# A change to a kernel

A Trainium2 kernel in raw Bass. Each change is traced through the code before it is run; then its result is given, and at the end why.

## The inputs

From the reference program:

~~~python
D_MODEL = 1024
BATCH = 1
SEQ = 256
DEPTH = 1
N_META = 16
CHUNK = 128
PAD = CHUNK - N_META
CONF_WIDTH = D_MODEL
CONF_KERNEL = 31
SSM_INNER = 2 * D_MODEL
SSM_HEAD_DIM = 64
SSM_HEADS = SSM_INNER // SSM_HEAD_DIM
SSM_GROUPS = 4
SSM_STATE = 128
SSM_CONV = 7
XBC_WIDTH = SSM_INNER + 2 * SSM_GROUPS * SSM_STATE
N_BRANCHES = 2
N_EXPERTS = 16
CAPACITY_FACTOR = 2
EXPERT_FF = 2 * D_MODEL
OFF_CONF = 0
OFF_Z = OFF_CONF + 2 * CONF_WIDTH
OFF_XBC = OFF_Z + SSM_INNER
OFF_DT = OFF_XBC + XBC_WIDTH
OFF_GATE = OFF_DT + 2 * SSM_HEADS
IN_WIDTH = OFF_GATE + N_BRANCHES * D_MODEL
EPS = 1e-6
GLA_HEADS = 4
GLA_DK = 64
GLA_DV = 128
GLA_GATE_RANK = 16
GLA_GATE_TEMP = 16.0
GLA_CHUNK = 64
SWA_HEADS = 8
SWA_KV_HEADS = 2
SWA_HEAD_DIM = 64
SWA_WINDOW = 128
SWA_BLOCK = 128
PEER_HEADS = 8
PEER_N_KEYS = 128
PEER_N_EXPERTS = PEER_N_KEYS * PEER_N_KEYS
PEER_QUERY_DIM = 256
PEER_TOPK = 16
PEER_TOKEN_BLOCK = 128
RMS_EPS = 1e-6
GLA_QK_WIDTH = GLA_HEADS * GLA_DK
def setup_inputs(seed=0):
    out = dict(first_inputs(seed))
    for name, value in second_inputs(seed + 1).items():
        if name != "x":
            out[name + "_2"] = value
    return out
def setup_inputs(seed=0):
    import zlib
    import numpy as np
    out = dict(_drawn_inputs(seed))
    spreads = {}
    factors = {'b_conf_dw': 3.736,
     'conf_ln_g': 6.147,
     'conf_ln_b': 6.094,
     'b_ssm_conv': 3.054,
     'ssm_d': 6.537,
     'w_ssm_norm': 4.605,
     'w_norm_ffn': 3.852,
     'norm1_g_2': 7.273,
     'norm2_g_2': 64.0,
     'b_gla_alpha_2': 8.0,
     'gla_norm_g_2': 24.645,
     'swa_sinks_2': 40.28,
     'swa_norm_g_2': 64.0,
     'final_g_2': 8.111}
    for name, (base, spread) in spreads.items():
        noise = np.random.default_rng([zlib.crc32(name.encode()), seed]).standard_normal(out[name].shape)
        drawn = base * np.exp(spread * noise) if base else spread * noise
        out[name] = __import__('jax').numpy.asarray(drawn.astype(out[name].dtype))
    for name, factor in factors.items():
        out[name] = (out[name] * factor).astype(out[name].dtype)
    return out
~~~

## The kernel

This version passes the check below. Parts that the changes do not touch are left out, as marked.

~~~python
from contextlib import ExitStack
import concourse.bass as bass
from concourse import mybir
P = 128
F32 = mybir.dt.float32
F32R = mybir.dt.float32r
U32 = mybir.dt.uint32
ACT = mybir.ActivationFunctionType
ALU = mybir.AluOpType
AX_X = mybir.AxisListType.X
D = 1024
KT = D // P
SEQ = 256
# ... lines 14 to 167 left out
def in_projection(nc, s):
    w = s.w
    BANKS = 4
# ... lines 171 to 204 left out
    with nc.Block() as block:
# ... lines 206 to 209 left out
        def _(pe):
            for i, (kind, m, unit, c) in enumerate(tiles):
                for at, ready, src, bank, done in ((SUM_AT, conf_done, s.conf, 4, summed), (VAR_AT, squared, squares, 5, var)):
                    if (kind, m) == at:
# ... lines 214 to 218 left out
                if i >= BANKS:
                    pe.wait_ge(evacuated, i - BANKS + 1)
                bank = s.ps[:, i % BANKS, :]
# ... lines 222 to 232 left out
        def _(act):
# ... lines 234 to 237 left out
            for i, (kind, m, unit, c) in enumerate(tiles):
# ... lines 239 to 251 left out
                src = s.ps[:, i % BANKS, 0:T]
                if kind == "a":
                    ins = act.activation(s.cpad[:, m, CONF_PAD:CONF_PAD + T], src, ACT.Copy)
# ... lines 255 to 258 left out
                elif kind == "x":
                    ins = act.activation(s.xpad[:, m, SSM_PAD:SSM_PAD + T], src, ACT.Copy)
# ... lines 261 to 266 left out
                else:
                    for j, (t0, n) in enumerate(TT):
                        ins = act.activation(s.dt_raw[0:n, j, :], s.ps[0:n, i % BANKS, j * 64:j * 64 + 64], ACT.Copy)
# ... lines 270 to 326 left out
SCANS = (FWD, BWD)
SCAN_COLS = [sum(n for _, n, _ in scan) for scan in SCANS]
DECAYS = 4
def ssd_prepare(nc, s):
# ... lines 331 to 353 left out
    with nc.Block() as block:
        @block.vector
        def _(dve):
# ... lines 357 to 365 left out
            for g in range(GROUPS):
                dve.wait_ge(cb, 3 * (g + 1))
                for j, (t0, n) in enumerate(TT):
                    for scan, mask, off in ((FWD, s.upto, 0), (BWD, s.since, SCAN_COLS[0])):
                        c0, width, at = scan[j]
                        last = dve.tensor_tensor(s.cb[0:n, g, off + at:off + at + width],
# ... lines 372 to 378 left out
        def _(act):
            for j, (t0, n) in enumerate(TT):
                for q in range(IT // 4):
                    i = 4 * j + q
                    act.wait_ge(xt, i + 1)
                    act.activation(s.x_tok[0:n, j, 512 * q:512 * q + 512], s.ps[0:n, 5 + i % 3, :], ACT.Copy)\
# ... lines 385 to 415 left out
def ssd_scan(nc, s):
# ... lines 417 to 451 left out
    with nc.Block() as block:
# ... lines 453 to 456 left out
        def _(pe):
# ... lines 458 to 465 left out
            for i in range(PASSES):
                h, d = i // 2, i % 2
                for r, at in enumerate(ADA_PASSES):
                    if i in at:
                        ada_products(pe, r, at.index(i))
# ... lines 471 to 478 left out
                for j, (t0, n) in enumerate(TT):
                    c0, width, at = SCANS[d][j]
                    last = pe.matmul(out[:, c0:c0 + width], xd(i)[0:n, j, :], s.decays[i % DECAYS][0:n, at:at + width],
# ... lines 482 to 487 left out
        def _(act):
            def scale_x(i):
# ... lines 490 to 492 left out
                for j, (t0, n) in enumerate(TT):
                    last = act.activation(xd(i)[0:n, j, :], s.x_tok[0:n, j, 64 * h:64 * h + 64], ACT.Copy,
# ... lines 495 to 498 left out
            for i in range(PASSES):
                h, d = i // 2, i % 2
                if i in (at.stop + 3 for at in ADA_PASSES):
                    r = i // 22
                    act.wait_ge(ada_done, r + 1)
                    for j in range(4):
                        act.activation(s.modrow[32 * j:32 * j + 1, r, :], s.ps[32 * j:32 * j + 1, 6 + r % 2, :],
                                       ACT.Copy).then_inc(ada_row, 1)
# ... lines 507 to 524 left out
        def _(dve):
# ... lines 526 to 531 left out
            def exponents(i):
# ... lines 533 to 536 left out
                for j, (t0, n) in enumerate(TT):
                    c0, width, at = SCANS[d][j]
                    dve.tensor_scalar(s.decays[i % DECAYS][0:n, at:at + width], s.ps[0:n, i % ROWS, c0:c0 + width],
# ... lines 540 to 554 left out
def project(nc, s, name, units, tiles, src, n, evacuate):
    BANKS = 8
# ... lines 557 to 560 left out
    with nc.Block() as block:
# ... lines 562 to 565 left out
        def _(pe):
            for i, (unit, c, width) in enumerate(tiles):
                wt = s.w.wait(pe, unit)
                if i >= BANKS:
                    pe.wait_ge(out, i - BANKS + 1)
                for k in range(kt):
                    last = pe.matmul(s.ps[0:width, i % BANKS, 0:n], wt[:, k, c:c + width], src[:, k, :],
# ... lines 573 to 575 left out
        def _(dve):
            for i, (_, _, width) in enumerate(tiles):
                dve.wait_ge(tiled, i + 1)
                evacuate(dve, i, s.ps[0:width, i % BANKS, 0:n]).then_inc(out, 1)
# ... lines 580 to 598 left out
def route(nc, s):
# ... lines 600 to 605 left out
    with nc.Block() as block:
# ... lines 607 to 611 left out
        def _(pe):
# ... lines 613 to 645 left out
            for half in range(2):
                for m in range(KT):
                    i = KT * half + m
                    if i >= 3:
                        pe.wait_ge(gathered_out, i - 2)
                    for j, (t0, n) in enumerate(TT):
                        for part in (s.tok_hi, s.tok_lo):
                            last = pe.matmul(s.ps[:, 5 + i % 3, 0:SLOTS // 2], part[0:n, j, P * m:P * m + P],
                                             s.onehot[0:n, j, SLOTS // 2 * half:SLOTS // 2 * (half + 1)],
# ... lines 655 to 657 left out
        def _(act):
            for j, (t0, n) in enumerate(TT):
                for q in range(2):
                    i = 2 * j + q
                    act.wait_ge(tok, i + 1)
                    act.activation(s.tok_hi[0:n, j, 512 * q:512 * q + 512], s.ps[0:n, 5 + i % 3, :], ACT.Copy)\
# ... lines 664 to 666 left out
            for half in range(2):
                for m in range(KT):
                    i = KT * half + m
                    act.wait_ge(gathered, i + 1)
                    act.activation(s.picked[:, m, SLOTS // 2 * half:SLOTS // 2 * (half + 1)],
                                   s.ps[:, 5 + i % 3, 0:SLOTS // 2], ACT.Copy).then_inc(gathered_out, 1)
            act.wait_ge(gathered_out, 2 * KT)
        @block.vector
        def _(dve):
# ... lines 676 to 697 left out
            for r in range(ROUNDS):
                at = slice(8 * r, 8 * r + 8)
                link(dve.max(s.top[:, at], s.work[:, :]))
                link(dve.max_index(s.top_at[:, at], s.top[:, at], s.work[:, :]))
                if r + 1 < ROUNDS:
                    link(dve.match_replace(s.work[:, :], s.top[:, at], s.work[:, :], -1.0))
# ... lines 704 to 710 left out
            for j in range(3):
                for half in range(2):
                    last = dve.tensor_scalar(s.onehot[:, j, SLOTS // 2 * half:SLOTS // 2 * (half + 1)],
                                             s.ps[:, 3 + half, 0:SLOTS // 2], s.row[:, j:j + 1], None, ALU.is_equal)
# ... lines 715 to 730 left out
def experts(nc, s):
# ... lines 732 to 743 left out
    with nc.Block() as block:
# ... lines 745 to 764 left out
        def _(pe):
            for sem in (products, turned, down, scattered):
                pe.sem_inc(sem, FIRST)
            with pe.Fori(0, EXPERTS) as e:
# ... lines 769 to 777 left out
                for c in range(2):
# ... lines 779 to 784 left out
                    for j in range(2):
                        wd = arrived(pe, e, 8 + 2 * c + j).rearrange("p (q n) -> p q n", q=4)
                        for q in range(4):
                            for half in range(2):
                                last = pe.matmul(s.ps[HALF * half:HALF * half + CAP, 5, :],
                                                 s.hidden_t[:, c, q, HALF * j:HALF * j + CAP],
                                                 wd[:, q, 512 * half:512 * half + 512],
# ... lines 792 to 801 left out
        def _(act):
            with act.Fori(0, EXPERTS) as e:
# ... lines 804 to 809 left out
                act.activation(s.y[:, :], s.ps[0:PAIR, 5, :], ACT.Copy).then_inc(y_out, 1)
# ... lines 811 to 837 left out
QT = SEQ // P
SWA_HEADS = 8
def by_tokens(nc, s):
# ... lines 841 to 844 left out
    with nc.Block() as block:
# ... lines 846 to 849 left out
        def _(pe):
# ... lines 851 to 855 left out
            for j in range(QT):
# ... lines 857 to 862 left out
        def _(act):
            for j in range(QT):
                act.wait_ge(done, 2 * j + 1)
                act.activation(s.v_gla[:, j, :], s.ps[:, 2 * j, :], ACT.Copy)
                act.wait_ge(done, 2 * j + 2)
                act.activation(s.v_swa[:, j, :], s.ps[:, 2 * j + 1, 0:P], ACT.Copy).then_inc(out, 1)
            act.activation(s.r_gla[:, :, :], s.r_gla[:, :, :], ACT.Silu)
            act.wait_ge(out, QT)
# ... lines 871 to 879 left out
def linear_attention(nc, s):
    cum, names = s.cum, ("refs", "q_in", "q_exp", "q_out", "k_in", "k_exp", "k_out", "scores", "masked", "o", "o_copied",
                         "squared", "summed", "std", "done")
    refs, q_in, q_exp, q_out, k_in, k_exp, k_out, scores, masked, o_done, o_out, squared, summed, std, done = (
        s.sem(f"gla_{k}") for k in names)
    tiles = [(b, j) for b in range(GLA_BLOCKS) for j in range(QT) if GLA_BLOCK * (b + 1) > P * j]
    with nc.Block() as block:
        @block.vector
        def _(dve):
# ... lines 889 to 918 left out
            for h in range(GLA_HEADS):
                dve.wait_ge(scores, h + 1)
                dve.tensor_tensor(s.sc_gla[:, h, :, :], s.ps[:, h, :].rearrange("p (j t) -> p j t", j=QT),
# ... lines 922 to 931 left out
        def _(pool):
            pool.memset(s.causal[:, :, :], 1.0).then_inc(done, 1)
            pool.wait_ge(done, 1)
            pool.affine_select(out=s.causal[:, :, :], in_=s.causal[:, :, :], compare_op=ALU.is_ge, fill=0.0,
                               base=0, pattern=[[-P, QT], [1, SEQ]], channel_multiplier=-1).then_inc(done, 1)
        @block.scalar
        def _(act):
# ... lines 939 to 943 left out
            for h in range(GLA_HEADS):
                act.wait_ge(o_done, h + 1)
                act.activation(s.sq_gla[:, SEQ * h:SEQ * h + SEQ], s.ps[:, 4 + h % 2, 0:SEQ], ACT.Square).then_inc(squared, 1)
                act.activation(s.cat[:, h, :], s.ps[:, 4 + h % 2, 0:SEQ], ACT.Copy).then_inc(o_out, 1)
# ... lines 948 to 951 left out
        def _(pe):
            pe.wait_ge(refs, 1)
            pe.wait_ge(q_out, 1)
            for h in range(GLA_HEADS):
# ... lines 956 to 964 left out
                last.then_inc(scores, 1)
            for h in range(GLA_HEADS):
# ... lines 967 to 969 left out
                for j in range(QT):
                    last = pe.matmul(s.ps[:, 4 + h % 2, 0:SEQ], s.v_gla[:, j, GLA_DV * h:GLA_DV * h + GLA_DV],
                                     s.sc_gla[:, h, j, :], start=j == 0, stop=j == QT - 1)
# ... lines 973 to 977 left out
def window_attention(nc, s):
    PARTS = ((0, P, P), (P, 2 * P, 0))
    names = ("consts", "far", "scores", "maxed", "exp", "normed", "turned", "copied", "o", "o_out", "shift")
    consts, far, scores, maxed, exped, normed, turned, copied, o_done, o_out, shift = (s.sem(f"swa_{k}") for k in names)
    W = 3 * P
    with nc.Block() as block:
# ... lines 984 to 989 left out
                               base=P, pattern=[[-1, 2 * P]], channel_multiplier=1).then_inc(consts, 1)
            pool.wait_ge(consts, 2)
            pool.affine_select(out=s.dist[:, :], in_=s.dist[:, :], compare_op=ALU.is_ge, fill=-NEG,
                               base=-1, pattern=[[1, 2 * P]], channel_multiplier=-1).then_inc(far, 1)
        @block.tensor
        def _(pe):
            for h in range(SWA_HEADS):
                r, m = 64 * (h // 4), h % 4
                pe.matmul(s.ps[:, h, 0:P], s.q_swa[r:r + 64, m, 0:P], s.k_swa[r:r + 64, 0:P], start=True, stop=True)
                pe.matmul(s.ps[:, h, P:W], s.q_swa[r:r + 64, m, P:SEQ], s.k_swa[r:r + 64, 0:SEQ],
                          start=True, stop=True).then_inc(scores, 1)
            def turn(h):
                pe.wait_ge(normed, h + 1)
                if h >= 2:
                    pe.wait_ge(copied, h - 1)
                for q in range(3):
                    last = pe.matmul(s.ps[:, h % 2, P * q:P * q + P], s.sc_swa[:, h, P * q:P * q + P], s.ident[:, :],
                                     is_transpose=True, start=True, stop=True)
                last.then_inc(turned, 1)
            turn(0)
            for h in range(SWA_HEADS):
                r, m = 64 * (h // 4), h % 4
                if h + 1 < SWA_HEADS:
                    turn(h + 1)
                pe.wait_ge(copied, h + 1)
                out, v = s.ps[r:r + 64, 4 + m, :], s.v_swa
                pe.matmul(out[:, 0:P], v[:, 0, r:r + 64], s.p_t[:, h % 2, 0:P], start=True, stop=True)
                pe.matmul(out[:, P:SEQ], v[:, 0, r:r + 64], s.p_t[:, h % 2, P:2 * P], start=True, stop=False)
                pe.matmul(out[:, P:SEQ], v[:, 1, r:r + 64], s.p_t[:, h % 2, 2 * P:W], start=False, stop=True)\
                  .then_inc(o_done, 1)
        @block.vector
        def _(dve):
            link = lambda ins: s.dve.link(dve, ins)
            dve.wait_ge(far, 1)
            for h in range(SWA_HEADS):
                dve.wait_ge(scores, h + 1)
                for c, n, c0 in PARTS:
                    last = dve.scalar_tensor_tensor(s.sc_swa[:, h, c:c + n], s.dist[:, c0:2 * P],
                                                    -(2.0 ** -(h + 1)), s.ps[:, h, c:c + n], ALU.mult, ALU.add)
            link(last)
            for q, (c, n, _) in enumerate(PARTS):
                last = dve.tensor_reduce(s.max_swa[:, q, :], s.sc_swa[:, :, c:c + n], AX_X, ALU.max)
            link(last)
            for q in range(2):
                last = dve.tensor_tensor(s.max_swa[:, q, :], s.max_swa[:, q, :], s.col("sinks"), ALU.max)
            link(last)
            for q in range(2):
                last = dve.tensor_tensor(s.sink[:, q, :], s.col("sinks"), s.max_swa[:, q, :], ALU.subtract)
            link(last)
            dve.tensor_scalar(s.max_swa[:, :, :], s.max_swa[:, :, :], -1.0, None, ALU.mult).then_inc(maxed, 1)
            dve.wait_ge(exped, 1)
            link(dve.tensor_tensor(s.sum_swa[:, :, :], s.sum_swa[:, :, :], s.sink[:, :, :], ALU.add))
            link(dve.reciprocal(s.sum_swa[:, :, :], s.sum_swa[:, :, :]))
            for h in range(SWA_HEADS):
                for q, (c, n, _) in enumerate(PARTS):
                    last = dve.tensor_scalar(s.sc_swa[:, h, c:c + n], s.sc_swa[:, h, c:c + n],
                                             s.sum_swa[:, q, h:h + 1], None, ALU.mult)
                last.then_inc(normed, 1)
            for m in range(4):
                dve.wait_ge(o_done, m + 5)
                last = dve.tensor_copy(s.cat[:, 4 + m, :], s.ps[:, 4 + m, 0:SEQ])
            link(last)
        @block.scalar
        def _(act):
            act.wait_ge(maxed, 1)
            act.activation(s.sink[:, :, :], s.sink[:, :, :], ACT.Exp)
            for h in range(SWA_HEADS):
                for q, (c, n, _) in enumerate(PARTS):
                    last = act.activation(s.sc_swa[:, h, c:c + n], s.sc_swa[:, h, c:c + n], ACT.Exp,
                                          bias=s.max_swa[:, q, h:h + 1], accum_out=s.sum_swa[:, q, h:h + 1])
            last.then_inc(exped, 1)
            for h in range(SWA_HEADS):
                act.wait_ge(turned, h + 1)
                if h >= 2:
                    act.wait_ge(o_done, h - 1)
                act.activation(s.p_t[:, h % 2, :], s.ps[:, h % 2, 0:W], ACT.Copy).then_inc(copied, 1)
KEYS = 128
PEER_HEADS = 8
TOPK = 16
LISTS = PEER_HEADS * TOPK
# ... lines 1070 to 1091 stand in the diff
                wt = w.wait(pe, u_q + m // 4)
                if m >= BANKS:
                    pe.wait_ge(query_out, m - BANKS + 1)
                for k in range(KT):
                    last = pe.matmul(s.ps[:, m % BANKS, 0:SEQ], wt[:, k, P * (m % 4):P * (m % 4) + P], s.m2[:, k, :],
                                     start=k == 0, stop=k == KT - 1)
                last.then_inc(query, 1)
                if m:
                    score(m - 1)
            score(QUERIES - 1)
            for b in range(BATCHES):
                pe.wait_ge(lists, b + 1)
                for j in range(QT):
                    for q in range(3):
                        last = pe.matmul(s.ps[HALF * b:HALF * b + HALF, j, P * q:P * q + P],
                                         s.lists[:, b, q, HALF * j:HALF * j + HALF], s.ident[:, :],
                                         start=True, stop=True)
# ... lines 1109 to 1131 stand in the diff
                rows = slice(HALF * b, HALF * b + HALF)
                for j in range(QT):
                    act.activation(s.lists_t[rows, :, P * j:P * j + P],
                                   s.ps[rows, j, 0:3 * P].rearrange("p (q t) -> p q t", q=3), ACT.Copy).then_inc(turned_out, 1)
            act.wait_ge(turned_out, BATCHES * QT)
        @block.vector
        def _(dve):
            link = link_of(dve)
            def top16(values, best, where):
                n = len(values)
                for i in range(n):
                    last = dve.max(best[i][:, 0:8], values[i])
                link(last)
                for i in range(n):
                    last = dve.max_index(where[i][:, 0:8], best[i][:, 0:8], values[i])
                link(last)
                for i in range(n):
                    last = dve.match_replace(values[i], best[i][:, 0:8], values[i], -3.0e38)
                link(last)
                for i in range(n):
                    last = dve.max(best[i][:, 8:16], values[i])
                link(last)
# ... lines 1154 to 1168 stand in the diff
                link(dve.tensor_tensor(s.cand[:, :, :, :], v1.unsqueeze(3).to_broadcast(shape),
                                       v2.unsqueeze(2).to_broadcast(shape), ALU.add))
                flat = s.cand[:, :, :, :].rearrange("p h a b -> p h (a b)")
                gate = s.lists[:, b, 2, :].rearrange("p (h k) -> p h k", h=PEER_HEADS)
                top16([flat[:, h, :] for h in range(PEER_HEADS)], [gate[:, h, :] for h in range(PEER_HEADS)],
                      [s.pair[:, h, :] for h in range(PEER_HEADS)])
                dve.tensor_scalar(s.half_i[:, 0, :, :], s.pair[:, :, :], 4, None, ALU.logical_shift_right)
                link(dve.tensor_scalar(s.half_i[:, 1, :, :], s.pair[:, :, :], TOPK - 1, None, ALU.bitwise_and))
                link(dve.tensor_copy(s.half_f[:, :, :, :], s.half_i[:, :, :, :]))
                link(dve.tensor_copy(s.first[:, :], gate[:, :, 0:1].rearrange("p h o -> p (h o)")))
                dve.tensor_tensor(gate, gate, s.first[:, :].unsqueeze(2).to_broadcast([P, PEER_HEADS, TOPK]), ALU.subtract)\
                   .then_inc(shifted, 1)
                for q in range(2):
                    hit = s.cand[:, :, :, :]
                    link(dve.tensor_tensor(hit.rearrange("p h k a -> p (h k) a"),
                                           s.half_f[:, q, :, :].rearrange("p h k -> p (h k)").unsqueeze(2).to_broadcast([P, LISTS, TOPK]),
                                           s.iota[:, 0:TOPK].unsqueeze(1).to_broadcast([P, LISTS, TOPK]), ALU.is_equal))
                    link(dve.tensor_tensor(hit, hit, s.place_f[:, PEER_HEADS * q:PEER_HEADS * (q + 1), :].unsqueeze(2)
                                           .to_broadcast(shape), ALU.mult))
                    link(dve.tensor_reduce(s.lists[:, b, q, :], hit.rearrange("p h k a -> p (h k) a"), AX_X, ALU.add))
                dve.wait_ge(exped, b + 1)
                link(dve.tensor_reduce(s.first[:, :], gate, AX_X, ALU.add))
                link(dve.reciprocal(s.first[:, :], s.first[:, :]))
                dve.tensor_tensor(gate, gate, s.first[:, :].unsqueeze(2).to_broadcast([P, PEER_HEADS, TOPK]), ALU.mult)\
                   .then_inc(lists, 1)
TOKENS = 4
BANKS_W = 4
BODY = BANKS_W * TOKENS
def peer_weights(nc, s):
    e1, e2, gate = (s.lists_t[:, q, :] for q in range(3))
    hot1, gated, hot2, product, out, m2_hi, m2_lo = (
        s.sem(f"weights_{k}") for k in ("hot1", "gated", "hot2", "product", "out", "m2_hi", "m2_lo"))
    shape = [P, TOKENS, KEYS]
    with nc.Block() as block:
        @block.sync
        def _(sp):
            for q in range(PEER_SLOTS):
                sp.dma_start(s.v_rows[:, q, :], s.d["peer_v"][:, q, :]).then_inc(s.v_in[q], 16)
            sp.wait_ge(m2_lo, 1)
            for q in range(PEER_SLOTS):
                sp.dma_start(s.u_rows[:, q, :], s.d["peer_u"][q]).then_inc(s.u_in[q], 16)
        @block.vector
        def _(dve):
            dve.wait_ge(m2_hi, 1)
            dve.tensor_tensor(s.m2_lo[:, :, :], s.m2, s.m2_hi[:, :, :].bitcast(F32), ALU.subtract).then_inc(m2_lo, 1)
            with dve.Fori(0, SEQ // BODY) as g:
                for b in range(BANKS_W):
                    dve.wait_ge(product, BANKS_W * g + b + 1)
                    at = bass.ds(g * BODY + b * TOKENS, TOKENS)
                    for hot, e, sem in ((s.hot1, e1, hot1), (s.hot2, e2, hot2)):
                        dve.tensor_tensor(hot[:, b, :, :], s.iota[:, 0:KEYS].unsqueeze(1).to_broadcast(shape),
                                          e[:, at].unsqueeze(2).to_broadcast(shape), ALU.is_equal).then_inc(sem, 1)
        @block.gpsimd
        def _(pool):
            with pool.Fori(0, SEQ // BODY) as g:
                for b in range(BANKS_W):
                    pool.wait_ge(hot1, BANKS_W * g + b + 1)
                    pool.tensor_tensor(s.hot1[:, b, :, :], s.hot1[:, b, :, :],
                                       gate[:, bass.ds(g * BODY + b * TOKENS, TOKENS)].unsqueeze(2).to_broadcast(shape),
                                       ALU.mult).then_inc(gated, 1)
        @block.tensor
        def _(pe):
            pe.sem_inc(product, BANKS_W)
            with pe.Fori(0, SEQ // BODY) as g:
                for b in range(BANKS_W):
                    pe.wait_ge(gated, BANKS_W * g + b + 1)
                    pe.wait_ge(hot2, BANKS_W * g + b + 1)
                    pe.wait_ge(out, BANKS_W * g + b + 1)
                    for t in range(TOKENS):
                        last = pe.matmul(s.ps[:, b, P * t:P * t + P], s.hot1[:, b, t, :], s.hot2[:, b, t, :],
                                         start=True, stop=True)
                    last.then_inc(product, 1)
        @block.scalar
        def _(act):
            act.activation(s.m2_hi[:, :, :], s.m2, ACT.Copy).then_inc(m2_hi, 1)
            act.sem_inc(out, BANKS_W)
            with act.Fori(0, SEQ // BODY) as g:
                for b in range(BANKS_W):
                    act.wait_ge(product, BANKS_W * g + b + 1 + BANKS_W)
                    act.activation(s.weight[:, bass.ds(g * BODY + b * TOKENS, TOKENS), :],
                                   s.ps[:, b, :].rearrange("p (t e) -> p t e", t=TOKENS), ACT.Copy).then_inc(out, 1)
# ... lines 1250 to 1252 left out
def peer_experts(nc, s):
# ... lines 1254 to 1270 left out
    def v_products(pe, g, q, stop=False):
# ... lines 1272 to 1274 left out
        for a, v, sem in ((s.act_hi, s.v_hi, act_lo), (s.act_lo, s.v_hi, v_lo), (s.act_hi, s.v_lo, None)):
            for j in range(QT):
                for half in range(2):
                    last = pe.matmul(s.ps[:, 4 + 2 * j + half, :], a[:, q % 2, P * j:P * j + P],
                                     v[:, 512 * half:512 * half + 512], start=False, stop=stop and sem is None,
# ... lines 1280 to 1283 left out
    def upper_u(act, g, q):
        arrived(act, s.u_in, g, q)
        act.activation(s.u_hi[:, :], s.u_rows[:, q % PEER_SLOTS, :], ACT.Copy).then_inc(u_hi, 1)
# ... lines 1287 to 1290 left out
    with nc.Block() as block:
# ... lines 1292 to 1321 left out
        def _(act):
            def key(g, q, last=False):
# ... lines 1324 to 1329 left out
                act.activation(s.act_hi[:, q % 2, :], s.act2[:, q % 2, :], ACT.Copy).then_inc(act_hi, 1)
                arrived(act, s.v_in, g, q)
                act.wait_ge(used, i + FIRST)
                act.activation(s.v_hi[:, :], s.v_rows[:, q % PEER_SLOTS, :], ACT.Copy).then_inc(v_hi, 1)
# ... lines 1334 to 1340 left out
            for bank in range(4):
                act.activation(s.y2[:, bank // 2, 512 * (bank % 2):512 * (bank % 2) + 512], s.ps[:, 4 + bank, :],
                               ACT.Copy).then_inc(y_out, 1)
# ... lines 1344 to 1367 left out
def peer_residual(nc, s):
    turned, added = s.sem("resid_turned"), s.sem("resid_added")
    with nc.Block() as block:
        @block.tensor
        def _(pe):
            for k in range(KT):
                for j in range(QT):
# ... lines 1375 to 1384 left out
def second_block(nc, s, opener, first_part):
    mod = lambda i: s.mod[:, KT * i:KT * i + KT]
    u0 = s.in2_first
    with ExitStack() as stage:
# ... lines 1389 to 1391 left out
        s.v_gla, s.v_swa = sb("v_gla", [P, QT, 512]), sb("v_swa", [P, QT, P])
# ... lines 1393 to 1407 left out
        with ExitStack() as inner:
            sb = opener(inner)
            s.ref, s.keys = sb("ref", [P, 2 * GLA_BLOCKS]), sb("keys", [P, 2, KEPT[-1]])
            s.sc_gla, s.causal = sb("sc_gla", [P, GLA_HEADS, QT, SEQ]), sb("causal", [P, QT, SEQ])
# ... lines 1412 to 1423 left out
    with ExitStack() as stage:
        sb = opener(stage)
        s.q_peer, s.peer_keys = sb("q_peer", [P, 2 * PEER_HEADS, SEQ]), sb("peer_keys", [P, 2, KEYS])
        s.keys_in = start_load(nc, s, "keys", s.peer_keys[:, :, :], s.d["peer_keys"].rearrange("a d n -> d a n"))
        s.peer_s = sb("peer_s", [P, QT, 2 * PEER_HEADS, KEYS])
        s.best, s.place = (sb(k, [P, QT, 2 * PEER_HEADS, TOPK], dt) for k, dt in (("best", F32), ("place", U32)))
        s.place_f, s.cand = sb("place_f", [P, 2 * PEER_HEADS, TOPK]), sb("cand", [P, PEER_HEADS, TOPK, TOPK])
        s.pair, s.half_i = sb("pair", [P, PEER_HEADS, TOPK], U32), sb("half_i", [P, 2, PEER_HEADS, TOPK], U32)
        s.half_f, s.first = sb("half_f", [P, 2, PEER_HEADS, TOPK]), sb("first", [P, PEER_HEADS])
        s.lists = sb("lists", [P, QT, 3, LISTS])
        peer_lists(nc, s)
    first_part.close()
    with ExitStack() as stage:
# ... lines 1437 to 1441 left out
        s.y2 = flat[:, 0:QT * D].rearrange("p (j n) -> p j n", j=QT)
# ... lines 1443 to 1456 left out
def build_program(nc, d, out):
    s = Core()
    s.nc, s.d, s.out = nc, d, out
    with ExitStack() as whole:
# ... lines 1461 to 1463 left out
        s.sem = lambda name: whole.enter_context(nc.semaphore(name))
        s.ps = whole.enter_context(nc.psum_tensor("ps", [P, 8, 512], F32))
# ... lines 1466 to 1485 left out
        with ExitStack() as mixer:
# ... lines 1487 to 1497 left out
            with ExitStack() as stage:
# ... lines 1499 to 1506 left out
                flat, at = s.u[:, :, :].rearrange("p k t -> p (k t)"), 0
                cut = {}
                for k, n in (("dt", 192), ("a", 192), ("neg_cs", 192), ("a_exp", 64), ("csT", T), ("xd", 4 * 192), ("c_act", KT)):
                    cut[k], at = flat[:, at:at + n], at + n
# ... lines 1511 to 1593 left out
def layout(x):
# ... lines 1595 to 1629 left out
    arrays["peer_keys"] = np.stack([np.asarray(x["peer_keys_1_2"])[0].T, np.asarray(x["peer_keys_2_2"])[0].T])
# ... lines 1631 to 1642 left out
~~~

## The check

Each version is built for the chip and then run in the instruction-level simulator with its race detector on. The run must end, and the outputs must be finite and agree with the reference within bounds. A version can fail by a data race, a semaphore race, a deadlock, NaN or inf, wrong values, a read of memory that it has not written, or a refusal by the build. The simulator fills memory that was never written with NaN and refuses most reads of bytes that still belong to an earlier tile. The race detector takes semaphore waits and drains, with what follows from them, as order. Queue order serves between TensorE's matmuls and transposes, except in the row-tile case below; on another engine it does not order a compute instruction's write after an earlier compute instruction's read, whatever the distance. It also counts as data races, when nothing orders them, two engines on one PSUM bank and 32-partition quadrant, reads included; two matmuls from different row tiles of one tiling mode into one bank and quadrant; and two Pool instructions in which different Q7 cores both read or both write the same 16 partitions, the cores being counted from each operand's start partition. A wait on an engine's compute instruction covers its earlier compute instructions. Most reads of SBUF or PSUM bytes last written under another tensor's name are refused, padding included.

## Change 1, to the kernel above

~~~diff
--- before.py
+++ after.py
@@ -1070,22 +1070,24 @@
 def peer_lists(nc, s):
     link_of = lambda dve: (lambda ins: s.dve.link(dve, ins))
     w, u_q = s.w, s.in2_first + 7
-    BANKS, GROUP, BATCHES = 4, 4, 2
+    BANKS, BATCHES = 4, 2
     QUERIES = 2 * PEER_HEADS
     names = ("query", "query_out", "scores", "scores_out", "shifted", "exp", "lists", "turned", "turned_out")
     query, query_out, scores, scores_out, shifted, exped, lists, turned, turned_out = (s.sem(f"peer_{k}") for k in names)
+    def scores_at(h, j):
+        return s.ps[:, 4 + 2 * (h // 2 % 2) + j, 2 * P * (h % 2):2 * P * (h % 2) + 2 * P]
     with nc.Block() as block:
         @block.tensor
         def _(pe):
             def score(m):
-                g, half = m // GROUP, m % 2
+                h, half = m // 2, m % 2
                 pe.wait_ge(query_out, m + 1)
-                if g >= 2:
-                    pe.wait_ge(scores_out, QT * (g - 1))
+                if h >= 4:
+                    pe.wait_ge(scores_out, QT * (h - 3))
                 for j in range(QT):
-                    last = pe.matmul(s.ps[:, 4 + 2 * (g % 2) + j, P * (m % GROUP):P * (m % GROUP) + P],
-                                     s.q_peer[:, m, P * j:P * j + P], s.peer_keys[:, half, :], start=True, stop=True)
-                if m % GROUP == GROUP - 1:
+                    last = pe.matmul(scores_at(h, j)[:, P * half:P * half + P], s.q_peer[:, m, P * j:P * j + P],
+                                     s.peer_keys[:, half, :], start=True, stop=True)
+                if half:
                     last.then_inc(scores, 1)
             pe.wait_ge(s.keys_in, 16)
             for m in range(QUERIES):
@@ -1109,23 +1111,22 @@
                 last.then_inc(turned, 1)
         @block.scalar
         def _(act):
-            def scores_of(g):
-                act.wait_ge(scores, g + 1)
+            def scores_of(h):
+                act.wait_ge(scores, h + 1)
                 for j in range(QT):
-                    act.activation(s.peer_s[:, j, :, :].rearrange("p (a h) n -> p h a n", a=2)[:, 2 * g:2 * g + 2],
-                                   s.ps[:, 4 + 2 * (g % 2) + j, :].rearrange("p (h a n) -> p h a n", h=2, a=2),
-                                   ACT.Copy).then_inc(scores_out, 1)
+                    act.activation(s.peer_s[:, j, :, :].rearrange("p (a h) n -> p h a n", a=2)[:, h],
+                                   scores_at(h, j).rearrange("p (a n) -> p a n", a=2), ACT.Copy).then_inc(scores_out, 1)
             def exp_of(b):
                 act.wait_ge(shifted, b + 1)
                 act.activation(s.lists[:, b, 2, :], s.lists[:, b, 2, :], ACT.Exp).then_inc(exped, 1)
             for m in range(QUERIES):
                 act.wait_ge(query, m + 1)
                 act.activation(s.q_peer[:, m, :], s.ps[:, m % BANKS, 0:SEQ], ACT.Copy).then_inc(query_out, 1)
-                if m % GROUP == 0 and m:
-                    scores_of(m // GROUP - 1)
-                if m == QUERIES - 2:
+                if m % 2 == 0 and m:
+                    scores_of(m // 2 - 1)
+                if m == QUERIES - 3:
                     exp_of(0)
-            scores_of(QUERIES // GROUP - 1)
+            scores_of(PEER_HEADS - 1)
             exp_of(1)
             for b in range(BATCHES):
                 act.wait_ge(turned, b + 1)
@@ -1154,15 +1155,15 @@
                 for i in range(n):
                     last = dve.max_index(where[i][:, 8:16], best[i][:, 8:16], values[i])
                 link(last)
-            def best_of(g):
-                dve.wait_ge(scores_out, QT * (g + 1))
-                at = [(j, half, h) for j in range(QT) for half in range(2) for h in (0, 1)]
-                where = [PEER_HEADS * half + 4 * j + 2 * (g % 2) + h for j, half, h in at]
-                top16([s.peer_s[:, j, PEER_HEADS * half + 2 * g + h, :] for j, half, h in at],
-                      [s.best[:, g // 2, i, :] for i in where], [s.place[:, g // 2, i, :] for i in where])
+            def best_of(h):
+                dve.wait_ge(scores_out, QT * (h + 1))
+                at = [(j, half) for j in range(QT) for half in range(2)]
+                where = [PEER_HEADS * half + 4 * j + h % 4 for j, half in at]
+                top16([s.peer_s[:, j, PEER_HEADS * half + h, :] for j, half in at],
+                      [s.best[:, h // 4, i, :] for i in where], [s.place[:, h // 4, i, :] for i in where])
             for b in range(BATCHES):
-                best_of(2 * b)
-                best_of(2 * b + 1)
+                for h in range(4 * b, 4 * b + 4):
+                    best_of(h)
                 shape = [P, PEER_HEADS, TOPK, TOPK]
                 v1, v2 = s.best[:, b, 0:PEER_HEADS, :], s.best[:, b, PEER_HEADS:2 * PEER_HEADS, :]
                 dve.tensor_copy(s.place_f[:, :, :], s.place[:, b, :, :])
~~~

### Trace

1. Hunks in order.
- Hunk 1: `GROUP` goes. New `scores_at(h, j)` is PSUM bank `4 + 2 * (h // 2 % 2) + j`, columns `256 * (h % 2)` to +256. `score(m)` uses `h = m // 2`, waits `scores_out >= QT * (h - 3)` for h >= 4, and increments `scores` at each odd m.
- Hunk 2: `scores_of(h)` waits `scores >= h + 1` and copies half a bank per j into `s.peer_s`, incrementing `scores_out`. It is called at each even m > 0 and once after the loop. `exp_of(0)` moves from m = 14 to m = 13.
- Hunk 3: `best_of(h)` handles one head, waits `scores_out >= QT * (h + 1)`, writes `s.best` and `s.place` at `[h // 4, where]`.

2. Addresses. QT = 2, QUERIES = 16. The old target for m was bank `4 + 2 * (m // 4 % 2) + j`, column `128 * (m % 4)`. The new one is bank `4 + 2 * (h // 2 % 2) + j`, column `256 * (h % 2) + 128 * half`. For m = 3: bank 4 + j, column 384 in both. For m = 14: h = 7, bank 6 + j, column 256 in both. The placement is unchanged: heads 0, 1, 4, 5 use banks 4 and 5, heads 2, 3, 6, 7 use banks 6 and 7. Two consecutive heads share a bank, on all 128 partitions.

3. Counts. `scores` reaches 8; the last wait is `scores_of(7)` at 8. `scores_out` reaches 16; `best_of(7)` waits for 16 and `score(15)` waits for 2 * (7 - 3) = 8. Each has one incrementing engine, so no wait can be met by different increments.

4. Reuse of the same bytes. Head 4 overwrites head 0's columns in banks 4 and 5. `score(8)` waits `scores_out >= 2`, which are the two copies of `scores_of(0)`. Head 7 overwrites head 3 and waits for 8, the copies of `scores_of(3)`. Byte reuse is ordered.

5. Bank sharing: does ScalarE read one half of a bank while TensorE writes the other? Before, a bank pair was read only after all four m of the group had written it. Now `scores_of(0)` waits only `scores >= 1`, given by `score(1)`.
- TensorE order: query 0, query 1, `score(0)`, query 2, `score(1)`, query 3, `score(2)`, query 4, `score(3)`, query 5.
- ScalarE order: copy 0, copy 1, copy 2 (`query_out` becomes 3), `scores_of(0)`, copy 3 (`query_out` becomes 4).
- `score(2)` has h = 1, half = 0. Its only wait is `pe.wait_ge(query_out, m + 1)`, value 3, since `h >= 4` is false. It writes banks 4 and 5, columns 256 to 384.
- `scores_of(0)` reads banks 4 and 5, columns 0 to 256. It is issued directly after copy 2, the instruction whose increment releases `score(2)`.
- Order from read to write: `query_out >= 3` covers copy 2 and earlier ScalarE instructions, not the later `scores_of(0)`. The wait for query 3 is absent (`m >= BANKS` false).
- Order from write to read: `scores >= 1` comes from `score(1)`, which precedes `score(2)`; `query >= 3` comes from query 2, earlier still. Neither covers `score(2)`.
So a ScalarE read and a TensorE write of banks 4 and 5, all four quadrants, have no order on any schedule. The Trainium skill, page "PSUM — Partial Sum Buffer", states that two engines on one bank and quadrant collide even at disjoint columns, and that guarding must go by bank and quadrant rather than by address. The check counts this as a data race.

6. Later trips. `score(3)` waits `query_out >= 4`; copy 3 follows `scores_of(0)`, so that write is ordered. `scores_of(1)` at m = 4 reads banks 4 and 5 while `score(4)` writes 6 and 7, which is clean. `scores_of(2)` at m = 6 reads banks 6 and 7 and `score(6)` (h = 3) waits only `query_out >= 7`: the same conflict. At m = 10, `score(10)` (h = 5) waits `query_out >= 11` and `scores_out >= 4`, while `scores_of(4)` brings `scores_out` to 9 and 10: unordered again. At m = 14, `score(14)` waits `scores_out >= 8` against copies 13 and 14 of `scores_of(6)`. Four occurrences, the first at m = 2.

7. Does the earlier `exp_of(0)` close a cycle? At m = 13 ScalarE waits `shifted >= 1`. VectorE gives it after `best_of(0)` to `best_of(3)`, needing `scores_out >= 8`. `scores_of(3)` is issued at m = 8, before m = 13 on the ScalarE queue. It needs `scores >= 4` from `score(7)`, issued after query 8, which waits `query_out >= 5`; `score(7)` waits `query_out >= 8`. Copies 4 and 7 precede. No cycle. After it, copy 14 and onward proceed; `dve.wait_ge(exped, 1)` is met, and `best_of(4)` to `best_of(7)` need only ScalarE work that waits on TensorE. `exp_of(1)` follows `scores_of(7)`.

8. ScalarE self-waits through TensorE. `scores_of(h)` at m = 2h + 2 needs `score(2h + 1)`, which is issued after query 2h + 2 and waits `query_out >= 2h + 2`, already given by copy 2h + 1. For h = 7, `score(15)` waits `query_out >= 16`, given by the last copy before `scores_of(7)`. These all resolve.

9. Indices. The destination `[:, h]` of `p h a n` is `[P, 2, 128]`, rows `8 * a + h` of `s.peer_s[:, j]`; the source `p a n` with a = 2 is `[P, 2, 128]`. `best_of(h)` reads row `8 * half + h`, matching. `where` for h = 5 is 1, 5, 9, 13 in batch 1; the old g = 2, h = 1 gave `8 * half + 4 * j + 1` in batch 1, the same. Four heads per batch fill all 16 entries of `s.best[:, b]` and `s.place[:, b]` before `v1`, `v2` and `s.place_f` read them.

10. VectorE against ScalarE on `s.peer_s`. `match_replace` of head h rewrites rows h and 8 + h after `scores_out >= 2(h + 1)`; later copies write other rows. Each `top16` stage ends in `link(last)`, whose body is left out. The later list matmuls use banks 0 and 1, unchanged. Operands stay fp32, PSUM to SBUF on ScalarE, and no allocation changes.

11. Weighing. Shapes, counts and indices hold, no deadlock appears and the build has nothing new to refuse. The bank conflict of step 5 is unordered on every schedule and is met at m = 2, before any output exists. The forecast is a data race on PSUM banks 4 and 5 between the copies of `scores_of(0)` and the matmuls of `score(2)`.

Verdict before the run: it fails with a data race (chance of passing: 4 in 100).

### Result

The version failed with a data race.

~~~text
PsumBankConflict: PSUM bank conflict (core 0): PE WRITE(ps) and the earlier Activation READ(ps) both use PSUM bank 4, partitions 0-31, and nothing orders them: the earlier instruction is Activation instruction #623 and engine PE is only synchronized with Activation instructions through #622.
Prior Instruction I-6903 : ACT Activation wait:S[peer_scores]>=1 out=[dt.float32@peer_s_set:[[4096, 128], [1024, 2], [1, 128]]] in=[dt.float32@ps_set+2048:[[4096, 128], [1, 256]], 0, 1, 0] func=ActivationFunctionType.Copy  update:S[peer_scores_out]++1
Current Instruction I-6711 :  PE Matmult wait:S[peer_query_out]>=3 out=[dt.float32@ps_set+2304:[[4096, 128], [1, 128]]] in=[dt.float32@peer_keys_set:[[256, 128], [1, 128]], dt.float32@q_peer_set+512:[[4096, 128], [1, 128]]] start_tensor_calc=True stop_tensor_calc=True tile_size=(128, 128) tile_position=(0, 0) 
~~~

## Trying a fix

Step 5 of the trace found this: Activation #623 is the first copy of `scores_of(0)`, reading bank 4 from ps+2048; the PE write at ps+2304, behind `peer_query_out` >= 3, is `score(2)`, ordered only through #622. Consecutive heads need separate bank pairs, for all four occurrences in step 6.

~~~diff
--- before.py
+++ after.py
@@ -1076,5 +1076,5 @@
     query, query_out, scores, scores_out, shifted, exped, lists, turned, turned_out = (s.sem(f"peer_{k}") for k in names)
     def scores_at(h, j):
-        return s.ps[:, 4 + 2 * (h // 2 % 2) + j, 2 * P * (h % 2):2 * P * (h % 2) + 2 * P]
+        return s.ps[:, 4 + 2 * (h % 2) + j, 2 * P * (h // 2 % 2):2 * P * (h // 2 % 2) + 2 * P]
     with nc.Block() as block:
         @block.tensor
~~~

`score(2h)` waits for copy 2h, which ScalarE issues after `scores_of(h - 2)`, the last copy from that bank pair; `scores_of(h - 1)`, which may still run, reads the other pair. Bytes still return after four heads, so the `h >= 4` wait stays right, and no wait is added that could deadlock. What remains is a fault hidden behind the first, perhaps in the longer chain of `link` calls whose body is left out. Chance of passing: 92 in 100.

The patched version passed the check.

The pass confirms that alternating bank pairs removes the reported conflict and that no other fault was hidden behind it in the simulator; the patched version was not run on a chip. This is a cure: it adds no wait and keeps the per-head copies. Bank order now rests on `query_out` and on where ScalarE issues `scores_of`, since the `h >= 4` wait guards byte reuse.

## Why change 1 failed

The rule, from the message and the Trainium skill's page "PSUM — Partial Sum Buffer", is that two engines may not use one bank and quadrant unordered, even at disjoint columns. In the passing kernel `if m % GROUP == GROUP - 1` held the read until all four m had filled the bank pair, while the next group wrote the other pair. By that page a chip would raise `PSUM_COLLISION` and likely read wrong scores where the two overlap in time (not run).

The trace in hindsight. Step 5 decided it. Step 7 found no deadlock from moving `exp_of(0)` to m = 13, and step 8 none in the per-head `scores_of` calls; the patched version keeps both and the indices of step 9, and its pass settles all three in the simulator. The three later conflicts of step 6 were not reported by the run, since the report shows only the first, and the patch removes them with it by changing the placement of step 2. Step 10 rested on the body of `link`, which is left out; the pass bears it out in the simulator.

To carry over. When a change makes PSUM evacuation finer than a bank, check for each evacuating read that no matmul into another column range of the same bank and quadrant can run unordered with it. A wait that protects only reuse of the same bytes does not settle this.
